# A change to a kernel

A Trainium2 kernel in raw Bass. Each change is traced through the code before it is run; then its result is given, and at the end why.

## The inputs

From the reference program:

~~~python
D_MODEL = 1024
BATCH = 1
SEQ = 512
DEPTH = 2
GRID_W = 64
CTX_LEN = 256
GROUP_W = D_MODEL // 4
D_MIX = 4 * GROUP_W
NA_HEADS = 4
NA_HD = GROUP_W // NA_HEADS
NA_KH = 8
NA_KW = 16
MLA_HEADS = 4
MLA_NOPE = 64
MLA_ROPE = 32
MLA_V = GROUP_W // MLA_HEADS
MLA_Q_RANK = 256
MLA_KV_RANK = 128
DIFF_HEADS = 4
DIFF_V = GROUP_W // DIFF_HEADS
DIFF_QK = DIFF_V // 2
SSD_D_INNER = GROUP_W
SSD_HD = 64
SSD_HEADS = SSD_D_INNER // SSD_HD
SSD_GROUPS = 2
SSD_STATE = 128
SSD_CONV = 5
SSD_CHUNK = 64
SSD_XBC = SSD_D_INNER + 2 * SSD_GROUPS * SSD_STATE
NA_IN = 3 * NA_HEADS * NA_HD
MLA_IN = MLA_Q_RANK + MLA_KV_RANK + MLA_ROPE
DIFF_IN = 2 * DIFF_HEADS * 2 * DIFF_QK + DIFF_HEADS * DIFF_V
SSD_IN = SSD_D_INNER + SSD_XBC + 2 * SSD_HEADS
N_IN = NA_IN + MLA_IN + DIFF_IN + SSD_IN
SPLIT_AT = [NA_IN, NA_IN + MLA_IN, NA_IN + MLA_IN + DIFF_IN]
ROPE_DIM = 32
ROPE_BASE = 10000.0
Q_BLOCK = 128
MOE_GROUPS = 4
MOE_EPG = 4
MOE_EXPERTS = MOE_GROUPS * MOE_EPG
MOE_TOP_K = 2
~~~

The reference program's inputs, by name, type and shape:

~~~text
x: float32 [1, 512, 1024]
c: float32 [1, 1024]
ctx: float32 [1, 256, 1024]
c_ctx: float32 [1024]
w_mod: float32 [2, 1024, 6144]
b_mod: float32 [2, 6144]
g_mix: float32 [2, 1024]
w_in: float32 [2, 1024, 2984]
w_out: float32 [2, 1024, 1024]
na_g_q: float32 [2, 64]
na_g_k: float32 [2, 64]
na_rel_bias: float32 [2, 4, 15, 31]
mla_g_qa: float32 [2, 256]
mla_w_qb: float32 [2, 256, 384]
mla_g_kva: float32 [2, 128]
mla_w_kvb: float32 [2, 128, 512]
mla_g_q: float32 [2, 96]
mla_g_k: float32 [2, 96]
diff_g_q: float32 [2, 32]
diff_g_k: float32 [2, 32]
diff_lambda: float32 [2, 4, 32]
diff_g_sub: float32 [2, 64]
ssd_conv_w: float32 [2, 5, 768]
ssd_conv_b: float32 [2, 768]
ssd_dt_bias: float32 [2, 2, 4]
ssd_a_log: float32 [2, 2, 4]
ssd_d: float32 [2, 2, 4]
ssd_g_norm: float32 [2, 256]
g_ffn: float32 [2, 1024]
moe_w_group: float32 [2, 1024, 4]
moe_b_group: float32 [2, 4]
moe_w_expert: float32 [2, 1024, 16]
moe_b_expert: float32 [2, 16]
moe_w_gate: float32 [2, 16, 1024, 512]
moe_w_up: float32 [2, 16, 1024, 512]
moe_w_down: float32 [2, 16, 512, 1024]
~~~

## The kernel

This version passes the check below. Parts that the changes do not touch are left out, as marked.

~~~python
from contextlib import ExitStack
import math
import numpy as np
import concourse.bass as bass
from concourse import mybir
ALU = mybir.AluOpType
ACT = mybir.ActivationFunctionType
AX = mybir.AxisListType
F32 = mybir.dt.float32
I32 = mybir.dt.int32
P = 128
D = 1024
# ... lines 13 to 26 left out
DQK = 32
# ... lines 28 to 39 left out
EXP, EPG, GROUPS, FF = 16, 4, 4, 512
# ... lines 41 to 118 left out
    for L in range(LAYERS):
# ... lines 120 to 143 left out
def build(nc, io, out):
    st = ExitStack()
    with st:
        sems = {}
        def S(name):
            if name not in sems:
                sems[name] = st.enter_context(nc.semaphore(name))
            return sems[name]
# ... lines 152 to 154 left out
        X = sb("arena", ARENA)
# ... lines 156 to 212 left out
        def streams(lo, hi):
            r = []
            if lo < CTX:
                r.append((1, lo, CTX))
            r.append((0, max(lo, CTX), hi))
# ... lines 218 to 220 left out
        def segs(lo):
            return [(0, 512), (512, N)] if lo == 0 else [(CTX, N)]
# ... lines 223 to 266 left out
        def grid_cols(v, lo, width):
            return bc(v[:, CTX + lo:CTX + lo + 1], (1, width), (GRID, 8))
# ... lines 269 to 285 left out
        for L in range(LAYERS):
# ... lines 287 to 294 left out
                    O_SLOT[u - 3], O_COL[u - 3], O_ENG[u - 3] = (slot_n - 1, 2 * P, f[-1][3]) if joined else (slot_n, 0, "d")
                    SET[u - 3] = (u - 3) % 2
                    slot_n += 0 if joined else 1
        def shared(u, q):
            return F_SLOT[u, q] in (O_SLOT[u - 1],) if u else False
        def slots_before(L, par):
            last = max(n for u, n in O_SLOT.items() if u < U0[L] + len(UN[L]))
            return (last + 2 - par) // 2
        def last_fill(u):
            return F_SLOT[u, len(fills(u)) - 1]
        def regions(u):
            return [2 * ((2 * u + k) % 3) for k in range(2)]
        def score_cols(u, k):
            b = regions(u)[k]
            w = {True: 512, False: 512 if ALLU[u][0] == "na" else N}[ALLU[u][2] < CT]
            return PS[:, b:b + 2, :].rearrange("p b n -> p (b n)")[:, 0:w]
        def prob(u, k, w=N):
            a = prob_at[(2 * u + k) % 6]
            return ar(a, w)
        PT_AT = [[PNK, PDK], list(PT_B)]
        def probT(u, k):
            a = PT_AT[SET[u]][k]
            return p[:, :, a:a + 256]
        def fill_dst(u, k, c0, nc_):
            if ALLU[u][2] < CT:
                return probT(u, k)[:, 0:CT, :]
            return probT(u, k)[:, c0:c0 + nc_, 0:P]
        def out_parts(u, o):
            g, h, t = ALLU[u]
            if g == "dif":
                return [(od[:, t + x, HD * h:HD * h + HD], o[:, x * HD:(x + 1) * HD], att_cols(2, u, 0)[:, x:x + 1])
                        for x in range(CT if t < CT else 1)]
            v = oT[:, (0 if g == "na" else 2) + h // 2]
            if t < CT:
                return [(v[:, 0:CTX], o[:, 0:CTX], None)]
            if g == "mla":
                return [(v[:, t * P:(t + 1) * P], o[:, 0:P], None)]
            j = t - CT
            return [(grid_cols(v, c0, w), bc(o[:, x:x + 1], (8, w), (1, 8)), None)
                    for c0, w, x in ([(16 * j + 8, 16, 0)] if j < 3 else [(GRID - 8, 8, 0), (0, 8, 64)])]
        def od_evacs(L, par):
            last = max(s for u, s in O_SLOT.items() if u < U0[L] + len(UN[L]) and ALLU[u][0] == "dif")
            return (last + 2 - par) // 2
        def near_blocks(kind, t, v, b):
            if t < CT:
                return [(v[:, 0:2, t * P:(t + 1) * P], PS[:, b, 0:2 * P].rearrange("p (q n) -> p q n", q=2))]
            r0 = 2 * (t - CT)
            return [(bc(v[:, 0, CTX + at + r0:CTX + at + r0 + 1], (N, 2), (1, 2), (8, w)),
                     bc(PS[:, b, c0:c0 + 1], (P, 2), (GRID, 2), (1, w)))
                    for c0, w, at in (((8, GRID - 8, 0), (0, 8, SEQ - 64)) if kind == 3 else ((0, GRID, 0),))]
        def fin_dst(L, f):
            half, i = FIN[L][f]
            c, t = 4 + 2 * half, out_tiles(L)[i]
            return bc(oT[:, c, t * P:t * P + 1], (P, 2), (N, 2), (1, P))
        KT = [[(kind, t) for kind in range(4) for t in (range(NT) if kind % 2 == 0 else out_tiles(L))] for L in range(LAYERS)]
        KT0 = [0, len(KT[0])]
        KTN = [[sum(1 for kind, _ in KT[L] if kind < q) for q in range(5)] for L in range(LAYERS)]
        KT_JOB = [{24 + q: [2 * q, 2 * q + 1] for q in range(6)}, {23 + q: [2 * q, 2 * q + 1] for q in range(5)}]
        KT_JOB[0].update({30 + q: [KTN[0][2] + q] for q in range(NT)})
        KT_JOB[1].update({28 + q: [KTN[1][2] + 3 * q + x for x in range(3)] for q in range(2)})
        NDK_SQ, NDK_SQRT, NDQ_SQ, NDQ_SQRT = [22, 22], [25, 25], [29, 27], [31, 28]
        def kt_evs(L, kind, par):
            return (KT0[L] + KTN[L][kind] + 1 - par) // 2
        FIN = [[(half, i) for half in range(2) for i in range(0, len(out_tiles(L)), 2)] for L in range(LAYERS)]
        FIN0 = [0, len(FIN[0])]
        FIN_AT = [len(UN[L]) - len(UN[L]) // 8 for L in range(LAYERS)]
        SU = []
        for L in range(LAYERS):
            o0, o1 = [0, 1, 2, 3, 4, 5], [1, 0, 5, 4, 3, 2]
            SU += [(L, dd, o[i]) for i in range(NT) for dd, o in ((0, o0), (1, o1))]
        YU = [0]
        for L, dd, t in SU:
            YU.append(YU[-1] + (1 if t in out_tiles(L) else 0))
        ITEMS = [rank_items(L)[0] for L in range(LAYERS)]
        NI = [len(it) for it in ITEMS]
        I0 = [0, NI[0]]
        SUBS = [[(k, q) for k, it in enumerate(ITEMS[L]) for q in range(it[2])] for L in range(LAYERS)]
        NS = [len(x) for x in SUBS]
        G0 = [0, NS[0]]
        def subs_through(L, r):
# ... lines 375 to 381 stand in the diff
            return k + 1 if k >= TAIL_I[L] else k
        def item_par(L, k):
            return ring_i(L, k) % 2
        def parity_items(L, k):
            return sum(1 for l2 in range(L + 1) for j in range(NI[l2]) if item_par(l2, j) == item_par(L, k) and (l2 < L or j < k))
        def stores(L, par, k):
            return 4 * sum(1 for l2 in range(L + 1) for j in range(NI[l2]) if item_par(l2, j) == par and (l2 < L or j < k))
        def slot_loads(n, L, pos):
            return sum(1 for l2 in range(L + 1) for j in range(EXP - 1)
                       if ring_e(l2, j) % n == ring_e(L, pos) % n and (l2 < L or j <= pos))
        def slot_before(n, L, pos):
            r = ring_e(L, pos) - n
            return None if r == TAIL_E[L] else r - 1 if r > TAIL_E[L] else r
        def next_item(L, g):
            k, q = SUBS[L][g]
            n = ITEMS[L][k][2]
            return k + 1 if q == max(n - 2, 0) and k + 1 < NI[L] else None
        OT0 = [0, NT]
        OTN = [NT, NT - CT]
        modrow_at = [(A_F + 8192, A_C + 12288), (A_F + 8128, A_F + 8640), (A_F + 8192, A_F + 8704)]
        silu_c = [ar(A_F + 8704, 32 * DC), ar(A_D + 4096, 32 * DC), ssd[:, 0:32 * DC]]
        def modrow(i):
            return ar(modrow_at[mod_part(i)][i % 2], 512)
        def mod_w(i):
            return ar(MOD_AT[i], 4096)
        rs = ar(A_F + 3264, N)
        wqb = ar(A_D, 768)
        wkvb = ar(A_D + XW, 512)
        sca = A_F + F_KM
        scs = A_F + F_KM + 3328
        nds = A_F + 8 * N
        def cT(t):
            return ar(scs + 384 * (t % 2), 384).rearrange("p (c n) -> p c n", c=3)
        def sq_m(t):
            return ar(scs + 768 + 768 * (t % 2), 768)
        def ncol(L, kind, n=P):
            return cols[0:n, COL_N + 4 * L + kind:COL_N + 4 * L + kind + 1]
        def att_cols(kind, u, k=0, n=4):
            a = 16 * kind + 4 * (u % 4) + (2 * k if ALLU[u][2] < CT else k)
            return att[:, a:a + n]
        def ratio_cols(u, n):
            return att[:, 48 + 2 * (u % 4):48 + 2 * (u % 4) + n]
        sq_dif = ar(A_D + 2048, NT * GW).rearrange("p (t d) -> p t d", t=NT)
        sq_scan = p[:, :, PSQ:PSQ + GW]
        near4 = ar(A_D, HEADS * 2 * NEAR).rearrange("p (h q n) -> p h q n", h=HEADS, q=2)
        wo_at = [A_E + c * D for c in range(3)] + [A_E + 4096 + c * D for c in range(3)] + [A_D, A_D + D]
        def wo(c, m):
            return ar(wo_at[c] + m * P, P)
        def sv(k):
            return ssd[:, k * 48:(k + 1) * 48].rearrange("p (t h) -> p t h", t=NT)
        def GMb(w):
            return ar(sca + 256 * (YU[w] % 2), 256)
        def Mall(w):
            return ar(sca + 512 + 512 * (YU[w] % 2), 512)
        def Mb(w, h):
            return Mall(w)[:, h * P:(h + 1) * P]
        def xdt(w):
            return ar(sca + 1536 + 256 * (w % 2), 256)
        def xdte(w):
            return ar(sca + 2048 + 256 * (w % 2), 256)
        def state(dd):
            return ar(sca + 2560 + 256 * dd, 256)
        ytmp = ar(sca + 3072, 256)
        yacc = ar(A_RAW, NT * GW).rearrange("p (t d) -> p t d", t=NT)
        ftok = ar(A_F, 2 * D).rearrange("p (b n) -> p b n", b=2)
        wr = ar(A_F + 2 * D + N, DC * 32).rearrange("p (k n) -> p k n", k=DC)
        RT = A_F + 4 * D
        def r_(off, n):
            return ar(RT + off, n)
        r_lg = r_(0, 120).rearrange("p (t n) -> p t n", t=NT)
        r_oh = [r_(420, 96).rearrange("p (t e) -> p t e", t=NT), r_(516, 96).rearrange("p (t e) -> p t e", t=NT)]
        r_pre = r_(852, (NT + 1) * EXP).rearrange("p (t e) -> p t e", t=NT + 1)
        lgT = ar(A_F + 2 * D, N)
        oh_row = ar(A_F + 6 * D, TOPK * NT * P).rearrange("p (k t n) -> p k t n", k=TOPK, t=NT)
        oh_blk = ar(A_F + 6 * D + TOPK * NT * P, TOPK * NT * NBMAX).rearrange("p (k t n) -> p k t n", k=TOPK, t=NT)
        r_sel = r_(612, 96).rearrange("p (t e) -> p t e", t=NT)
        def r6(k):
            return r_(168 + 6 * k, 6)
        def xg(par):
            return ar(M_X + par * D, D)
# ... lines 462 to 511 left out
        def _(sp):
# ... lines 513 to 547 left out
            for L in range(LAYERS):
# ... lines 549 to 614 left out
                def load_gate_up(pos):
                    e, r = expert_at(pos), ring_e(L, pos)
                    if pos >= 3:
                        q = slot_before(3, L, pos)
                        if q is None:
                            sp.wait_ge(S("xt_ps"), I0[L] + TAIL_I[L] + 1)
# ... lines 621 to 623 left out
                def load_down(pos):
                    e, r = expert_at(pos), ring_e(L, pos)
                    if pos >= 2:
                        q = slot_before(2, L, pos)
                        if q is None:
                            sp.wait_ge(S("xt_ps"), I0[L] + TAIL_I[L] + 1)
# ... lines 630 to 655 left out
                for pos in range(3, TAIL_E[L]):
                    load_gate_up(pos)
                    load_down(pos - 1)
                load_down(TAIL_E[L] - 1)
                lo, n_tail = tail_range(sp, L)
                with sp.Fori(0, n_tail) as i:
                    o = i + lo
                    e = sp.value_load(blk_e[0:1, bass.ds(i + (RANKED - 1), 1)], min_val=0, max_val=EXP - 1)
                    sp.wait_ge(S("t_pe"), 6 * o + (2 * L + 1))
                    sp.dma_start(gu_w(TAIL_E[L]), wgv[bass.ds(e, 1)].rearrange("e p k n -> p (e k) n")).then_inc(S("t_gu"), 16)
                    sp.wait_ge(S("t_pe"), 6 * o + (2 * L + 2))
                    sp.dma_start(down_w(TAIL_E[L]), wdv[bass.ds(e, 1)].rearrange("e p k n -> p (e k) n")).then_inc(S("t_wd"), 16)
                for pos in range(TAIL_E[L], EXP - 1):
# ... lines 669 to 676 left out
        def _(pe):
# ... lines 678 to 816 left out
            def attention(L):
# ... lines 818 to 820 left out
                def operands(u, k):
# ... lines 822 to 826 left out
                    lo = DQK * (2 * (h % 2) + k)
                    return qTn[lo:lo + DQK, 2 + h // 2], kTn[lo:lo + DQK, 2 + h // 2]
# ... lines 829 to 1077 left out
            def experts(L):
# ... lines 1079 to 1081 left out
                gu_free, wd_free = [subs_through(L, TAIL_E[L] - 3)], subs_through(L, TAIL_E[L] - 2)
                gt = first_sub(L, TAIL_I[L]) if TAIL_I[L] < NI[L] else NS[L]
# ... lines 1084 to 1133 left out
                def run(a, ga, gb):
                    x_transposes(a)
                    for g in range(ga, gb):
                        gate_up(g)
                        k = next_item(L, g)
                        if k is not None and k != TAIL_I[L]:
# ... lines 1140 to 1151 left out
                lo, n_tail = tail_range(pe, L)
                last_ones(gt)
                pe.wait_ge(S("xT_a"), I0[L] + TAIL_I[L])
                pe.wait_ge(S("xT_d"), I0[L] + TAIL_I[L])
                par = TAIL_I[L] % 2
                wg, wu, wd = gate_w(TAIL_E[L]), up_w(TAIL_E[L]), down_w(TAIL_E[L])
                with pe.Fori(0, n_tail) as i:
                    o = i + lo
# ... lines 1160 to 1185 left out
                if gt < NS[L]:
                    run(TAIL_I[L], gt, NS[L])
# ... lines 1188 to 1247 left out
        def _(act):
# ... lines 1249 to 1253 left out
            act.sem_inc(S("t_y"), 1)
# ... lines 1255 to 1470 left out
                    if O_ENG[u] != "a":
                        return
                    g, h, t = ALLU[u]
                    s, o = O_SLOT[u], PS[:, 6 + O_SLOT[u] % 2, O_COL[u]:512]
                    act.wait_ge(S("at_ps"), s + 1)
                    for dst, src, r in out_parts(u, o):
                        ins = act.activation(dst, src, ACT.Copy) if r is None else act.activation(dst, src, ACT.Copy, scale=r)
                    ins.then_inc(S(f"at_ev{s % 2}"), 1)
                for i in range(n + 3):
                    u = u0 + i
                    nf = len(fills(u - 2)) if 0 <= i - 2 < n else 0
                    if long_unit(L, i):
                        for q in range((nf + 1) // 2):
                            fill_evac(u - 2, q)
                        exps(u, 0)
                        for q in range((nf + 1) // 2, nf):
                            fill_evac(u - 2, q)
                        if i >= 3:
                            output(u - 3)
                        exps(u, 1)
                    else:
                        if nf:
                            fill_evac(u - 2, 0)
                        if i < n:
                            exps(u, 0)
                        for q in range(1, nf):
                            fill_evac(u - 2, q)
                        if i >= 3:
                            output(u - 3)
                        if i < n:
                            exps(u, 1)
                    if i == 0:
                        for n_ in range(KTN[L][3], KTN[L][4], 2):
                            key_evac(L, n_)
                    t0 = out_tiles(L)[0]
                    if i == FIN_AT[L]:
                        for par in range(2):
                            act.wait_ge(S(f"at_ev{par}"), od_evacs(L, par))
                        act.wait_ge(S("fin_in"), 2 * L + 1)
                        act.activation(sq_dif[:, t0:], od[:, t0:], ACT.Square).then_inc(S("fin_sq"), 1)
                    if i == FIN_AT[L] + 2:
                        act.wait_ge(S("var_f"), L + 1)
                        act.activation(ss[:, 5 * t0:30], ss[:, 5 * t0:30], ACT.Sqrt).then_inc(S("sqrt_f"), 1)
                for f in range(0, len(FIN[L]), 2):
                    act.wait_ge(S("fin_ps"), FIN0[L] + f + 1)
                    act.activation(fin_dst(L, f), PS[:, f, :].rearrange("p (t c n) -> p t c n", t=2, c=2), ACT.Copy
                                   ).then_inc(S("fin_ev0"), 1)
            def rows_and_route(L):
                n = OTN[L]
                for i in range(n):
                    act.wait_ge(S("ftok_ps"), OT0[L] + i + 1)
                    if cnt2(L, i):
                        act.wait_ge(S(f"f_out{i % 2}"), 16 * cnt2(L, i))
                    act.activation(ftok[:, i % 2, :], PS[:, 2 * (i % 2):2 * (i % 2) + 2, :].rearrange("p b n -> p (b n)"),
                                   ACT.Copy).then_inc(S("ftok_a"), 1)
                    act.wait_ge(S("ftok_a"), OT0[L] + i + 1)
                    t = out_tiles(L)[i]
                    act.dma_start(dram["f_rows"][t * P:(t + 1) * P, :], ftok[:, i % 2, :]).then_inc(S(f"f_out{i % 2}"), 16)
                if L == LAYERS - 1:
                    act.wait_ge(S("ftok_ps"), OT0[L] + OTN[L] + 1)
                    act.activation(gate_row, PS[:, 0:2, :].rearrange("p b n -> p (b n)"), ACT.Copy)
                    act.activation(gate_sub, PS[:, 2, 0:2 * P], ACT.Copy).then_inc(S("gates_ready"), 1)
                act.wait_ge(S("rt_in"), L + 1)
                act.activation(r_(120, 24), r_(120, 24), ACT.Exp)
                act.activation(r6(4), r6(4), ACT.Exp).then_inc(S("rt_exp"), 1)
            def experts(L):
                g0, it = G0[L], ITEMS[L]
                def x_evac(k):
                    n = SUB * it[k][2]
                    act.wait_ge(S("xt_ps"), I0[L] + k + 1)
                    act.activation(xT(item_par(L, k))[:, 0:512].rearrange("p (c n) -> p c n", c=4)[:, :, 0:n],
                                   PS[:, 0, :].rearrange("p (c n) -> p c n", c=4)[:, :, 0:n], ACT.Copy).then_inc(S("xT_a"), 1)
                def gate(g):
                    act.wait_ge(S("gu_ps"), g0 + g + 1)
                    if g >= 2:
                        act.wait_ge(S("h_done"), g0 + g - 1)
                    act.activation(silu_g(g), PS[:, 2 + g % 2, 0:P], ACT.Silu).then_inc(S("silu_done"), 1)
                def y_store(g):
                    k, sub = SUBS[L][g]
                    if L == 0:
                        act.wait_ge(S("dn_ps"), g0 + g + 1)
                        if sub == 0:
                            act.wait_ge(S(f"y_out{item_par(L, k)}"), 16 + 16 * stores(L, item_par(L, k), k))
                        act.activation(ysb(item_par(L, k))[:, sub * 256:(sub + 1) * 256], PS[:, 5 + g % 2, 0:256], ACT.Copy
                                       ).then_inc(S("y_a"), 1)
                    n = it[k][2]
                    if sub == n - 1:
                        act.wait_ge(S("y_a"), g0 + g + 1)
                        for q in range(4):
                            act.dma_start(y_item(k)[0:SUB * n, q * 256:(q + 1) * 256].rearrange("(b s) c -> s b c", s=SUB),
                                          ysb(item_par(L, k))[32 * q:32 * q + 32, 0:n * 256].rearrange("s (b c) -> s b c", c=256)
                                          ).then_inc(S(f"y_out{item_par(L, k)}"), 16)
                gt = first_sub(L, TAIL_I[L]) if TAIL_I[L] < NI[L] else NS[L]
                def run(a, ga, gb):
                    x_evac(a)
                    for g in range(ga, gb):
                        gate(g)
                        k = next_item(L, g)
                        if k is not None and k != TAIL_I[L]:
                            x_evac(k)
                        if g > ga + 1:
                            y_store(g - 2)
                run(0, 0, gt)
                lo, n_tail = tail_range(act, L)
                y_store(gt - 2)
                y_store(gt - 1)
                par = TAIL_I[L] % 2
                with act.Fori(0, n_tail) as i:
                    o = i + lo
                    act.wait_ge(S("t_pe"), 6 * o + (2 * L + 3))
                    act.activation(xT(par)[:, 0:512], PS[:, 0, :], ACT.Copy).then_inc(S("t_act"), 1)
                    act.wait_ge(S("t_pe"), 6 * o + (2 * L + 4))
                    act.activation(t_hid, PS[:, 2, :], ACT.Silu).then_inc(S("t_act"), 1)
                    act.wait_ge(S("t_pe"), 6 * o + (2 * L + 7))
                    if L == 0:
                        act.wait_ge(S(f"y_out{par}"), 16 + 16 * stores(L, par, TAIL_I[L]))
                        act.wait_ge(S("t_y"), 16 * o + 1)
                        act.activation(ysb(par)[:, 0:512], PS[:, 5, :], ACT.Copy).then_inc(S("t_act"), 1)
                    else:
                        act.sem_inc(S("t_act"), 1)
                    act.wait_ge(S("t_act"), 3 * o + 3)
                    act.wait_ge(S("t_dve"), 4 * o + 4)
                    act.dma_start(dram["y_rows"].rearrange("(b p) n -> b p n", p=P)[bass.ds(i + NI[L], 1)]
                                  .rearrange("b p n -> p (b n)"), ysb(par)).then_inc(S("t_y"), 16)
                if gt < NS[L]:
                    run(TAIL_I[L], gt, NS[L])
                    y_store(NS[L] - 2)
                    y_store(NS[L] - 1)
                act.wait_ge(S("t_y"), 16 * (n_tail + lo) + 1)
                act.sem_inc(S("y_all"), 1)
            for L in range(LAYERS):
                if L == 0:
                    cond_silu(0)
                    tokens_in()
                else:
                    tile_norm()
                in_proj(L)
                attention(L)
                if L == 0:
                    cond_silu(1)
                    cond_silu(2)
                mid_norm(L)
                rows_and_route(L)
                experts(L)
        @block.vector
        def _(dve):
            link = Chain(dve, S("dve_chain"))
            dve.wait_ge(S("tables_in"), 32)
            mul = ALU.mult
            for t in range(NT):
                dve.wait_ge(S("tok_ps"), t + 1)
                dve.tensor_copy(hT[:, 4:8, t * P:(t + 1) * P],
                                PS[:, 2 * (t % 2) + 1, :].rearrange("p (c n) -> p c n", c=4)).then_inc(S("tok_d"), 1)
            def mod_evac(i):
                dve.wait_ge(S("wmod_used"), 4 * (i + 1))
                if i >= 2:
                    dve.wait_ge(S("modc_ps"), i - 1)
                dve.tensor_copy(modrow(i), PS[:, mod_banks(i)[0] + i % 2, :]).then_inc(S("mod_ev"), 1)
            def mod_sum(i):
                L, n = mod_jobs[i]
                dve.wait_ge(S("modc_ps"), i + 1)
                dve.tensor_reduce(mod4[:, L, 4 * n:4 * n + 4, :],
                                  bc(PS[:, mod_banks(i)[1] + i % 2, 0:1], (P, 4), (1, 2), (32, 4)), AX.X, ALU.add)
            def mod_scale(L, j0, j1, ws):
                if L == 0 and j0 == 0:
                    dve.wait_ge(S("tables_in"), 32)
# ... lines 1637 to 2044 left out
            def route(L):
# ... lines 2046 to 2125 left out
                link(dve.tensor_scalar(base2, base2, float(P), float(P * (NI[L] + 1) - 1), mul, ALU.add))
# ... lines 2127 to 2163 left out
            def experts(L):
# ... lines 2165 to 2178 left out
                def y_gated(g):
                    k, sub = SUBS[L][g]
                    dve.wait_ge(S("dn_ps"), g0 + g + 1)
                    if sub == 0:
                        dve.wait_ge(S(f"y_out{item_par(L, k)}"), 16 + 16 * stores(L, item_par(L, k), k))
                        if k == TAIL_I[L] + 1:
                            dve.wait_ge(S("t_y"), 16 * (n_tail + lo) + 1)
# ... lines 2186 to 2199 left out
                gt = first_sub(L, TAIL_I[L]) if TAIL_I[L] < NI[L] else NS[L]
                def run(a, ga, gb):
                    x_evac(a)
                    for g in range(ga, gb):
                        up(g)
                        k = next_item(L, g)
                        if k is not None and k != TAIL_I[L]:
# ... lines 2207 to 2217 left out
                lo, n_tail = tail_range(dve, L)
                last_ones(gt)
                par = TAIL_I[L] % 2
                with dve.Fori(0, n_tail) as i:
                    o = i + lo
# ... lines 2223 to 2229 left out
                    dve.wait_ge(S(f"y_out{par}"), 16 + 16 * stores(L, par, TAIL_I[L]))
                    dve.wait_ge(S("t_y"), 16 * o + 1)
# ... lines 2232 to 2239 left out
                if gt < NS[L]:
                    run(TAIL_I[L], gt, NS[L])
# ... lines 2242 to 2294 left out
        def _(pool):
            pool.memset(zt[:, :], 0.0).then_inc(S("zeros"), 1)
            for L in range(LAYERS):
# ... lines 2298 to 2312 left out
                def token_rows(k):
                    n = SUB * ITEMS[L][k][2]
                    if k >= 2:
                        pool.wait_ge(S("xt_ps"), I0[L] + (k if TAIL_I[L] <= k <= TAIL_I[L] + 1 else k - 1))
# ... lines 2317 to 2319 left out
                for k in range(TAIL_I[L]):
                    token_rows(k)
                pool.wait_ge(S("xt_ps"), I0[L] + TAIL_I[L] - 1)
                lo, n_tail = tail_range(pool, L)
                with pool.Fori(0, n_tail) as i:
                    o = i + lo
                    pool.wait_ge(S("t_pe"), 6 * o + (2 * L + 1))
                    pool.tensor_copy(slot1[:, 0:1], slots[:, bass.ds(i + NI[L], 1)]).then_inc(S("t_slot"), 1)
                    pool.wait_ge(S("t_slot"), o + 1)
                    pool.nop(nofuse=True)
                    pool.indirect_dma_start(
                        out=xg(TAIL_I[L] % 2), out_offset=None, in_=dram["f_rows"],
                        in_offset=bass.IndirectOffsetOnAxis(ap=slot1[:, 0:1], axis=0)).then_inc(S("t_xg"), 16)
                for k in range(TAIL_I[L], NI[L]):
                    token_rows(k)
                for k in range(2):
                    pool.wait_ge(S(f"y_out{k}"), 16 + 16 * stores(L, k, NI[L]))
# ... lines 2337 to 2381 left out
~~~

## The check

Each version is built for the chip and then run in the instruction-level simulator with its race detector on. The run must end, and the outputs must be finite and agree with the reference within bounds. A version can fail by a data race, a semaphore race, a deadlock, NaN or inf, wrong values, a read of memory that it has not written, or a refusal by the build. The simulator fills memory that was never written with NaN and refuses most reads of bytes that still belong to an earlier tile.

## Change 1, to the kernel above

~~~diff
--- before.py
+++ after.py
@@ -375,7 +375,7 @@
             return G0[L] + sum(1 for k, _ in SUBS[L] if ITEMS[L][k][0] <= r)
         def first_sub(L, k):
             return SUBS[L].index((k, 0))
-        TAIL_E, TAIL_I = [EXP - 1, 12], [NI[0], 12]
+        TAIL_E, TAIL_I = [13, 12], [16, 12]
         def ring_e(L, pos):
             return pos + 1 if pos >= TAIL_E[L] else pos
         def ring_i(L, k):
~~~

### Trace

1. The diff has one hunk, and one line of it changes. `TAIL_E[0]` goes from 15 to 13 and `TAIL_I[0]` from `NI[0]` to 16, while layer 1 keeps 12 and 12. The functions `ring_e`, `ring_i`, `item_par`, `stores`, `slot_before` and `gt` follow. So do the weight slots, the `xg`/`xT`/`ysb` parities, and the place of the dynamic tail loop in layer 0 on every queue. No tile, bank or semaphore is added.

2. Weight rings, layer 0. Positions 0 to 12 keep rings 0 to 12, the tail takes 13, and positions 13 and 14 take 14 and 15.
   - `load_gate_up(13)`: 14-3=11, and `slot_before` returns 11. For position 14, 15-3=12 and it returns 12.
   - `load_down(13)`: 14-2=12. For position 14, 15-2=13 equals `TAIL_E`, so it returns None, which `sp.wait_ge(S("xt_ps"), I0[L] + TAIL_I[L] + 1)` handles.
   - That wait asks for the transpose of item 16, which PE issues only after its tail loop.
   
   The ring arithmetic holds. The other waits of these loaders are left out.

3. Does item 16 start rank 13? `rank_items` is left out, so this cannot be read. The pair (13, 16) fits 16 items over the first 13 ranks, followed by at least one item for each of positions 13 and 14. On that reading items 16 and 17 exist and `gt = first_sub(0, 16)` is less than `NS[0]`. The second `run(TAIL_I[L], gt, NS[L])` is now taken in layer 0; before, `TAIL_I[0] = NI[0]` skipped it.

4. Token buffers. Before the tail, Pool waits `xt_ps` at `TAIL_I[L] - 1` = 15, so item 14, the last user of parity 0, has been transposed. The tail gathers into `xg(0)`. `token_rows(16)` waits for 16 and fills parity 1 (ring 17), last used by item 15. `token_rows(17)` waits for 17 and fills parity 0 (ring 18). Item 16's transpose comes after the PE tail, so the tail's reads of `xg(0)` precede that fill. These close.

5. Output buffer `ysb`, layer 0. The tail has par = 16 % 2 = 0. ScalarE writes `ysb(par)[:, 0:512]`, then issues `act.dma_start(... ysb(par)).then_inc(S("t_y"), 16)`. The next trip waits `S("t_y"), 16 * o + 1`, which protects one trip from the one before. After the last trip nothing on that queue waits for `t_y` until `act.wait_ge(S("t_y"), 16 * (n_tail + lo) + 1)`, which stands after the second `run`.

6. Who reuses parity 0 next? Item 16 is ring 17, parity 1, so it is another buffer. Item 17 is ring 18, parity 0. In layer 0 `y_store` writes that buffer itself: `act.activation(ysb(item_par(L, k))...)`. Its waits are `dn_ps` and, at sub 0, `y_out0` at `16 + 16 * stores(0, 0, 17)`. The even items 0 to 14 are eight, so stores is 32 and the wait is 528. Tail stores increment `t_y`, not `y_out0`, so 528 can be met while the tail's last store still reads `ysb(0)`.

7. Does another line order it? VectorE has the matching guard in `y_gated`: `if k == TAIL_I[L] + 1: dve.wait_ge(S("t_y"), ...)`. `y_store` has no such line. Layer 1 never needed one, since its ScalarE copy is under `if L == 0`, and the old layer 0 had no item after the tail. Even if VectorE runs `y_gated` in layer 0, its wait stands on the VectorE queue. The printed ScalarE waits before the write, `xt_ps`, `gu_ps`, `h_done`, `dn_ps`, `y_out` and `y_a`, follow the items' compute and stores, and none counts `t_y`.

8. Could issue order on the ScalarE queue close it? The Trainium skill's DMA page says that completion is known only from the semaphore's full count, and that a DMA runs on engines that finish independently. The activation is a compute instruction behind a DMA that has only been issued. Its write of `ysb(0)[:, 0:256]` is therefore unordered with the store's read of the same bytes.

9. Does the tail run at all? `n_tail` comes from routing at run time. Sixteen experts are served by 15 static positions, so some block beyond them is likely.

10. Forecast: the rings and token buffers look consistent. The first fault expected is a write-after-read race on `ysb(0)`, between the tail's last store and ScalarE's copy for item 17 of layer 0. The remaining doubt is an empty tail, or fewer items than step 3 takes.

Verdict before the run: it fails with a data race (chance of passing: 12 in 100).

### Result

The version failed with a data race.

~~~text
RaceCondition: Single-core race (core 0)
WRITE(arena) without proper synchronization with prior op READ(arena) that updates t_y to 17, but this WRITE only waited on t_y >= 1. The prior op is SDMA packets on HWDGE queue of Activation (qActDynamicHW) engines 0,1,2,3,4,5,6,7,8,9,10,11,12,13,14,15 (#70 on engine 0).
Prior Instruction I-13207 : ACT DMACopy out=[dt.float32@y_rows_set:R[Activation_tmp_13205][[1024, 128], [1, 1024]], R64[Activation_bcreg1_lo:Activation_bcreg1_hi]] in=[dt.float32@arena_set+30720:[[43032, 128], [1, 1024]], R64[Activation_bcreg1_lo:Activation_bcreg1_hi]] queue=qActDynamicHW mode=Copy oob_is_err=True cce_op=AluOpType.bypass single_packet=False ant_dge_precooked=True  update:S[t_y]+=16
Current Instruction I-13246 : ACT Activation wait:S[y_out0]>=528 out=[dt.float32@arena_set+30720:[[43032, 128], [1, 256]]] in=[dt.float32@ps_set+2560:[[4096, 128], [1, 256]], 0, 1, 0] func=ActivationFunctionType.Copy  update:S[y_a]++1
~~~

## Trying a fix

Steps 5 to 7 found this fault. I-13207 is the tail store, which updates `t_y` to 17; I-13246 is the `y_store` copy for item 17, which waits `y_out0` at 528. Its queue had waited only for `t_y` at 1, so the `t_y` guard of `y_gated` belongs here too.

~~~diff
--- before.py
+++ after.py
@@ -1552,4 +1552,6 @@
                         if sub == 0:
                             act.wait_ge(S(f"y_out{item_par(L, k)}"), 16 + 16 * stores(L, item_par(L, k), k))
+                            if k == TAIL_I[L] + 1:
+                                act.wait_ge(S("t_y"), 16 * (n_tail + lo) + 1)
                         act.activation(ysb(item_par(L, k))[:, sub * 256:(sub + 1) * 256], PS[:, 5 + g % 2, 0:256], ACT.Copy
                                        ).then_inc(S("y_a"), 1)
~~~

Every tail store is already issued when ScalarE reaches the wait, so its count arrives without a deadlock, also with an empty tail. At one trip it is 17, the full count of the store. Item 17 is the first reuse of `ysb(0)`, and its later subs follow on the same queue. The remaining risk is a second hazard in left-out lines, such as bank 5 being rewritten by PE after the tail in layer 0; that leaves moderate doubt. Chance of passing: 77 in 100.

The patched version passed the check.

The pass confirms that the added wait closes the race on `ysb(0)` and that the hazard in left-out lines which the forecast feared, such as bank 5, did not show in this run; the patched version was not run on a chip. The patch cures the fault and keeps the whole change. It gives up the overlap of the tail's last store with item 17's copy, which was the race itself; what stands behind the wait on the ScalarE queue waits too.

## Why change 1 failed

The rule that decides is on the Trainium skill's DMA page: only the full semaphore count shows that a DMA has finished. Before the change, layer 0 had `TAIL_I` = `NI[0]`, so no item followed its tail, and layer 1's ScalarE copy is excluded by `if L == 0`. A chip could store item 17's values in the tail's rows; the work for item 16 in between may hide it.

The trace in hindsight. The forecast of the trace was right, and steps 5 to 8 decided it. The arithmetic of step 6 holds: eight even items give 32 stores and a wait of 528. Rings 17 and 18 and the weight waits of step 2 also recompute.

Step 3 guessed that items 16 and 17 exist, because `rank_items` is left out; the message confirms that item 17's copy was issued. Step 9 left open an empty tail; `t_y` reaching 17 shows that a trip was issued. Step 7 left open whether VectorE runs `y_gated` in layer 0. The message blames a ScalarE write, and the patched version passed with the wait added on the ScalarE queue alone.

To carry over. When a change to loop bounds lets static work follow a dynamic loop, check that every write that then reuses the loop's buffer is ordered after the loop's own last store, for instance by a wait for its full count on the writer's queue or through another engine that has waited for it. A wait for the static stores' semaphore does not count that store.
